# A change to a kernel

A Trainium2 kernel in raw Bass. Each change is traced through the code before it is run; then its result is given, and at the end why.

## The inputs

From the reference program:

~~~python
D_MODEL = 1024
BATCH = 1
SEQ = 1024
DEPTH = 1
DEC_BATCH = 8
DEC_SEQ = 1
PAST_LEN = 2048
PAGE_SIZE = 128
NSA_HEADS = 8
NSA_KV_HEADS = 2
NSA_HPG = NSA_HEADS // NSA_KV_HEADS
HEAD_DIM = 64
CMP_LEN = 32
CMP_STRIDE = 16
CMP_RATIO = CMP_LEN // CMP_STRIDE
CMP_HIDDEN = 256
SEL_BLOCK = 64
SEL_TOPK = 16
WINDOW = 512
Q_BLOCK = 128
SEL_BIG = 1e9
HG_HEADS = 4
HG_DK = 128
HG_DV = 128
HG_CHUNK = 64
REL_BUCKETS = 32
REL_MAX_DIST = 4096
D_FF = ((8 * D_MODEL // 3 + 127) // 128) * 128
CONV_W = 3
DN_ALPHA = (2.0 * DEPTH) ** 0.25
DN_BETA = (8.0 * DEPTH) ** -0.25
LN_EPS = 1e-5
NSA_QW = NSA_HEADS * HEAD_DIM
NSA_KVW = NSA_KV_HEADS * HEAD_DIM
HG_KW = HG_HEADS * HG_DK
HG_VW = HG_HEADS * HG_DV
IN_SIZES = (NSA_QW,) + (NSA_KVW,) * 6 + (3 * NSA_HEADS, HG_KW, HG_KW, HG_VW, HG_VW, 2 * D_MODEL)
D_IN = sum(IN_SIZES)
kernel_name = "nsa_hgrn2_parallel_deepnorm_adaln_step"
~~~

The reference program's inputs, by name, type and shape:

~~~text
x_prompt: float32 [1, 1024, 1024]
x_sample: float32 [8, 1, 1024]
cache_cmp_k: float32 [1, 160, 128, 2, 64]
cache_cmp_v: float32 [1, 160, 128, 2, 64]
cache_sel_k: float32 [1, 160, 128, 2, 64]
cache_sel_v: float32 [1, 160, 128, 2, 64]
cache_win_k: float32 [1, 8, 512, 2, 64]
cache_win_v: float32 [1, 8, 512, 2, 64]
state_hgrn: float32 [1, 8, 4, 128, 128]
state_ffn_conv: float32 [1, 8, 2, 2816]
page_table: int32 [8, 16]
c_prompt: float32 [1, 1024]
c_sample: float32 [8, 1024]
rel_table: float32 [32, 8]
hg_lower_bounds: float32 [2, 512]
w_ada: float32 [1, 1024, 6144]
b_ada: float32 [1, 6144]
w_in: float32 [1, 1024, 5400]
cmp_w1: float32 [1, 2, 2048, 256]
cmp_b1: float32 [1, 2, 256]
cmp_w2: float32 [1, 2, 256, 64]
cmp_b2: float32 [1, 2, 64]
cmp_pe: float32 [1, 2, 32, 64]
w_nsa_o: float32 [1, 512, 1024]
hg_norm_w: float32 [1, 128]
w_hg_o: float32 [1, 512, 1024]
w_out: float32 [1, 1024, 1024]
ln1_g: float32 [1, 1024]
ln1_b: float32 [1, 1024]
w_up: float32 [1, 1024, 2816]
w_gate: float32 [1, 1024, 2816]
conv_w: float32 [1, 3, 2816]
conv_b: float32 [1, 2816]
w_down: float32 [1, 2816, 1024]
ln2_g: float32 [1, 1024]
ln2_b: float32 [1, 1024]
~~~

## The kernel

This version passes the check below. Parts that the changes do not touch are left out, as marked.

~~~python
from contextlib import ExitStack
from collections import namedtuple
import math
import numpy as np
import concourse.bass as bass
from concourse import mybir
ALU = mybir.AluOpType
ACT = mybir.ActivationFunctionType
AX = mybir.AxisListType
F32 = mybir.dt.float32
F32R = mybir.dt.float32r
I32 = mybir.dt.int32
U32 = mybir.dt.uint32
P = 128
D = 1024
KD = D // P
L = 1024
NT = L // P
NB = 8
T = L + NB
# ... lines 21 to 34 left out
FF = 2816
FT = FF // P
# ... lines 37 to 88 left out
def build(nc, a, o):
# ... lines 90 to 92 left out
    def sem(name):
        if name in stores:
            return stores[name]
        held.append(nc.alloc_semaphore(name))
        return held[-1]
# ... lines 98 to 105 left out
    with ExitStack() as ctx:
        PS = ctx.enter_context(nc.psum_tensor("PS", [P, 8, 512], F32))
        m = {}
        m["ident"] = sb(ctx, "ident", [P, P])
# ... lines 110 to 116 left out
        m["x1"] = nc.dram_tensor("x1_rows", [T, D], F32)
# ... lines 118 to 120 left out
        with ExitStack() as left:
# ... lines 122 to 204 left out
            with hg:
# ... lines 206 to 218 left out
                m["E"], m["X"] = at("decays", [P, 3, L], 18592), at("X", [P, 3, L], 30880)
# ... lines 220 to 223 left out
                m["mix"] = at("mix", [P, KD, T], 33024)
                m["G1"] = at("merge_gate_1", [P, KD, T], 0)
# ... lines 226 to 232 left out
        m["h2l"] = sb(ctx, "part_lo_2", [P, KD, T], side="right")
        m["h2h"] = sb(ctx, "part_hi_2", [P, KD, T], side="right")
        def low(name, shape, offset, dt=F32):
            return nc.alloc_sbuf_tensor_at(name, shape, dt, offset=low0 + offset)
        m["ff_raw"] = low("w_raw", [P, 2, KD, 2 * P], 98976)
        m["ff_zu"], m["ff_zg"] = low("w_plain_up", [P, 2, 2, KD, P], 115360), low("w_plain_gate", [P, 2, 2, KD, P], 66048)
        for name, shape, offset in (("cw", [P, 4 * FT], low_at), ("decb", [P, FT, NB], low_at + 352), ("upl", [P, 2, FT], low_at + 1056)):
# ... lines 240 to 247 left out
    def __init__(self, eng, sem, n=0):
        self.eng, self.sem, self.n = eng, sem, n
# ... lines 250 to 259 left out
def modulation_and_norm(nc, a, o, m, PS, sem):
    ident, adaT, hTh, hTl, epsc, cT, bT, gsum = (m[x] for x in ("ident", "adaT", "hTh", "hTl", "epsc", "cT", "bT", "gsum"))
    w_dram = a["w_ada"][0].rearrange("(k p) n -> p k n", p=P)
    consts_in, c_in, x_in = sem("m_consts_in"), sem("m_c_in"), [sem("m_x_in0"), sem("m_x_in1")]
# ... lines 264 to 279 left out
    with ExitStack() as st:
# ... lines 281 to 284 left out
        hT = sb("hT", [P, KD, T])
# ... lines 286 to 294 left out
        def part(t, p):
            k, half = pieces[p]
            return t[:, :, L:T] if p == DECODE else t[:, k, 512 * half:512 * half + 512]
# ... lines 298 to 309 left out
        def _(sp):
# ... lines 311 to 320 left out
            sp.dma_start(x[:, 0:4, :], xs[:, 0:4, :]).then_inc(x_in[0], 16)
            block_in(0)
            block_in(1)
            sp.dma_start(x[:, 4:NT, :], xs[:, 4:NT, :]).then_inc(x_in[1], 16)
            sp.dma_start(x[0:NB, NT, :], a["x_sample"][:, 0, :]).then_inc(x_in[1], 16)
# ... lines 326 to 441 left out
        def _(v):
# ... lines 443 to 448 left out
            def normalized(x_part, mine):
                v.wait_ge(x_in[x_part], 16 * (x_part + 1))
# ... lines 451 to 468 left out
            def mods(pair):
                v.wait_ge(rowT_done, 2 * pair + 2)
                for q, t0 in enumerate((4 * pair, KD + 4 * pair)):
# ... lines 472 to 488 left out
            for n, p in enumerate(hi_dve):
# ... lines 490 to 514 left out
class SplitWeights:
    def __init__(self, nc, st, sem, name, width, placed=None):
        if placed is None:
            self.raw = st.enter_context(nc.sbuf_tensor(name + "_raw", [P, 2, 4, width], F32))
# ... lines 519 to 534 left out
    def low(self, pool, u, landed, cols=256):
        for s in range(2):
            pool.wait_ge(self.hi_done, 2 * u + s + 1)
            pool.wait_ge(self.raw_in[s], landed)
            k = slice(4 * s, 4 * s + 4)
            pool.tensor_tensor(r32(self.lo[:, u % 2, k, 0:cols]), self.raw[:, s, :, 0:cols], self.hi[:, u % 2, k, 0:cols],
                               ALU.subtract).then_inc(self.lo_done, 1)
    def ready(self, pe, u):
        pe.wait_ge(self.lo_done, 2 * u + 2)
def product(pe, out, left, right, tiles):
    for k in range(tiles):
        (lh, ll), (rh, rl) = left(k), right(k)
        for i, (x, y) in enumerate(((lh, rh), (lh, rl), (ll, rh))):
            last = pe.matmul(out, r32(x), r32(y), start=k + i == 0, stop=k == tiles - 1 and i == 2)
    return last
def products(pe, PS, events, weights, mm_done, even_read, odd_read, h_in=()):
    unit = -1
    for e, (u, left, right, rows, cols) in enumerate(events):
# ... lines 553 to 560 left out
W3 = T // 3
# ... lines 562 to 565 left out
def project_attention(nc, a, o, m, PS, sem):
    kv, qT, ksT, kwT, bg, ident = (m[x] for x in ("kv", "qT", "ksT", "kwT", "bg", "ident"))
    w_dram = a["w_in"][0].rearrange("(k p) n -> p k n", p=P)
    mm_done, spilled, weights = m["pa_mm"], sem("pa_spilled"), m["w_att"]
# ... lines 570 to 574 left out
    with ExitStack() as st:
# ... lines 576 to 578 left out
        for u, (z0, cols) in enumerate(units[:3]):
# ... lines 580 to 595 left out
        def _(sp):
            sp.dma_start(m["h_hi_dram"][:, :, :], m["hTh"][:, :, :]).then_inc(spilled, 16)
            sp.dma_start(m["h_lo_dram"][:, :, :], m["hTl"][:, :, :]).then_inc(spilled, 16)
            for u, (z0, cols) in enumerate(units):
# ... lines 600 to 626 left out
            for i, name in enumerate(("cmp_k", "cmp_v", "sel_k", "sel_v")):
# ... lines 628 to 632 left out
            for i, name in enumerate(("win_k", "win_v")):
# ... lines 634 to 716 left out
        def _(v):
# ... lines 718 to 728 left out
            for n, (dstT, c0, cols) in enumerate(((ksT, 0, 512), (ksT, 512, 512), (kwT, 0, 512), (kwT, 512, 512), (ksT, L, NB), (kwT, L, NB))):
                v.wait_ge(kT_done, n + 1)
                v.tensor_copy(dstT[:, c0:c0 + cols], PS[:, n, 0:cols]).then_inc(kT_read, 1)
def compress_and_decode(nc, a, o, m, PS, sem):
    ident, kcT, vc, kcTp, vcp, Qz, Qd, qT, rowsI, kv, ksT, kwT, bg, cp, da = (m[x] for x in (
        "ident", "kcT", "vc", "kcTp", "vcp", "Qz", "Qd", "qT", "rows", "kv", "ksT", "kwT", "bg", "cp", "da"))
# ... lines 735 to 766 left out
    with ExitStack() as st:
# ... lines 768 to 775 left out
        (blkmap, same, seqof, seqofT, headof, earlier, S, Z, SW, imp_ok, x3, mn, sm, coef, gd, PcT, imp, I, rank, smask, xn) = (da[x] for x in (
            "blkmap", "samegroup", "seqof", "seqof_t", "headof", "earlier", "S_sel", "first_scores", "S_win", "is_normal", "x3", "mins_dec",
            "sums_dec", "coef_dec", "gates_dec", "PcT", "imp", "imp_group", "rank_gt", "smask", "xn_dec"))
# ... lines 779 to 796 left out
        def _(sp):
            wa_dram = a["w_ada"][0].rearrange("(k p) n -> p k n", p=P)
            for n, ch in enumerate(LATE):
# ... lines 800 to 873 left out
        def _(pe):
# ... lines 875 to 933 left out
            def first_scores():
# ... lines 935 to 945 left out
                pe.matmul(PS[0:R, 3, 128:136], Qd[:, :], ksT[:, L:T], start=True, stop=True)
                pe.matmul(PS[0:R, 3, 136:144], Qd[:, :], kwT[:, L:T], start=True, stop=True)
# ... lines 948 to 995 left out
        def read_chunks(eng, odd, done):
            for k, (u, i, n, base) in enumerate(items):
# ... lines 998 to 1019 left out
        def read_keys(eng, odd, done):
            for k, (_, _, n, base) in enumerate(sel):
# ... lines 1022 to 1062 left out
        def _(v):
            own = Count(v, dve)
            for g in range(KV):
                r = slice(HD * g, HD * g + HD)
                q = qT[r, :, L:T].rearrange("p j b -> p b j")
# ... lines 1068 to 1188 left out
def decode_attention(nc, a, o, m, PS, sem):
    ident, kv, vc, Qz, rowsI, oT, da, cp = (m[x] for x in ("ident", "kv", "vc", "Qz", "rows", "oT", "da", "cp"))
# ... lines 1191 to 1212 left out
    (KwT, vw, seqof, S, Z, SW, x3, mn, sm, coef, gd, smask, PT, PTw, PcgT, XnT, xn, oR) = (da[x] for x in (
         "KwT", "vw_raw", "seqof", "S_sel", "first_scores", "S_win", "x3", "mins_dec", "sums_dec", "coef_dec", "gates_dec", "smask",
         "PT_dec", "PTw_dec", "PcgT", "XnT", "xn_dec", "o_rows_dec"))
# ... lines 1216 to 1233 left out
    def tensor(pe):
# ... lines 1235 to 1265 left out
        for i, (c0, cols) in enumerate(rev_pieces):
# ... lines 1267 to 1305 left out
    def scalar(act):
# ... lines 1307 to 1321 left out
        for n, (c0, cols) in enumerate(rev_pieces):
            act.wait_ge(rev_mm, n + 1)
            act.activation(revS[:, c0:c0 + cols], PS[0:HEADS, rev_bank[n % 2], 0:cols], ACT.Copy).then_inc(rev_read, 1)
    def vector(v):
# ... lines 1326 to 1365 left out
        for g in range(KV):
            r = slice(HD * g, HD * g + HD)
            src = PS[r, 7, 0:2 * P].rearrange("p (b h) -> p b h", h=32)[:, :, HPG * g:HPG * g + HPG]
            v.tensor_copy(oT[r, :, L:T], src.rearrange("p b j -> p j b")).then_inc(o_done, 1)
    return Programs(sync, gpsimd, tensor, scalar, vector)
def prompt_attention(nc, a, o, m, PS, sem):
    ident, kv, ksT, kwT, bg, kcTp, vcp, qT, oT = (m[x] for x in ("ident", "kv", "ksT", "kwT", "bg", "kcTp", "vcp", "qT", "oT"))
    assert L // SELB <= TOPK
# ... lines 1374 to 1382 left out
    for n, (j, i) in enumerate(steps):
# ... lines 1384 to 1399 left out
    with ExitStack() as st:
# ... lines 1401 to 1408 left out
        S_, W_, C_ = 0, L, L + WIN + P
        SW = L + WIN + 2 * P
        S = sb("scores", [P, 2, KV, SW])
# ... lines 1412 to 1456 left out
        def _(pe):
# ... lines 1458 to 1487 left out
            def transposes(n, g):
# ... lines 1489 to 1491 left out
                for G in of[n, g]:
                    bank_free(G)
                    for k, (kind, key) in enumerate(groups[G][1]):
# ... lines 1495 to 1508 left out
            def values(n):
# ... lines 1510 to 1516 left out
                for k, (kind, key) in enumerate(mine):
# ... lines 1518 to 1656 left out
def project_hgrn(nc, a, o, m, PS, sem, at, keep):
    iv, ohT, qh, kk, lf, fd, qd, kd, ident = (m[x] for x in ("iv", "ohT", "qh", "kk", "lf", "fd", "qd", "kd", "ident"))
# ... lines 1659 to 1662 left out
    mm_done, even_read, odd_read, lb_in, lb_mm, lb_ready, lb_exp, dve, sig_done, f_ready, ln_done = (sem("ph_" + x) for x in (
        "mm_done", "even_read", "odd_read", "lb_in", "lb_mm", "lb_ready", "lb_exp", "dve", "sig_done", "f_ready", "ln_done"))
    with ExitStack() as st:
# ... lines 1666 to 1676 left out
        for u, (out, h) in enumerate(heads):
# ... lines 1678 to 1772 left out
        def _(pool):
# ... lines 1774 to 1780 left out
            for J in range(3):
                pool.wait_ge(exp_done, J + 1)
                parts_over(pool)
                pool.tensor_tensor(pair_halves(X[:, J], J)[0], pair_halves(E[:, J], J)[0], pair_halves(kk[:, 0, 0:L], J)[0], ALU.mult)\
                    .then_inc(mul_done, 1)
        @block.vector
        def _(v):
            own = Count(v, dve)
            def first_difference(J):
                b0, b1 = pair_halves(lf[:, 0, 0:L], J)
# ... lines 1791 to 1809 left out
            for e in range(1, NEV, 2):
# ... lines 1811 to 1813 left out
                if e == ends[5] - 1:
# ... lines 1815 to 1819 left out
                    own(v.tensor_copy(fd[:, :, :], lf[:, :, L:T]))
                    own.wait()
                    v.tensor_copy(kd[:, :, :], kk[:, :, L:T]).then_inc(f_ready, 1)
                if e == ends[6] - 1:
                    v.wait_ge(even_read, ends[5] // 2)
                    v.wait_ge(odd_read, ends[5] // 2)
                    v.tensor_copy(qd[:, :, :], qh[:, :, L:T])
                h = (e - ends[6] - 3) // 2
                if 0 <= h < HH:
# ... lines 1829 to 1832 left out
                    if h == HH - 1:
                        v.wait_ge(scan_done, NT * HH)
                        v.tensor_scalar(nref[:, :, :], lf[:, :, 0:L].rearrange("p h (c n) -> p h c n", n=P)[:, :, :, P // 2 - 1], -1.0, None, ALU.mult)\
# ... lines 1836 to 1842 left out
                if e > ends[LAST - 1] + 3 and e % 2:
                    J = (e - ends[LAST - 1] - 4) // 2
                    v.wait_ge(exp_done, J + 1)
                    v.tensor_tensor(pair_halves(X[:, J], J)[1], pair_halves(E[:, J], J)[1], pair_halves(qh[:, 0, 0:L], J)[1], ALU.mult)\
# ... lines 1847 to 1854 left out
        last = act.activation(E[:, slot, q:q + 64], lf[:, h, q:q + 64], ACT.Exp, bias=nref[:, h, c:c + 1])
    return last
def hgrn_and_merge(nc, a, o, m, PS, sem, at):
    ident, iv, ss, qh, kk, lf, fd, qd, kd, eend, S, epsc, ohT = (m[x] for x in (
        "ident", "iv", "ss", "qh", "kk", "lf", "fd", "qd", "kd", "eend", "state", "epsc", "ohT"))
# ... lines 1860 to 1873 left out
    o_hi, o_low, mm_done, first, second, mixed = (sem("mx_" + x) for x in ("o_hi", "o_low", "mm_done", "first", "second", "mixed"))
# ... lines 1875 to 1878 left out
    with ExitStack() as st:
        E, X = m["E"], m["X"]
        Qb = at("Qb", [P, 2, L], 43168)
# ... lines 1882 to 1974 left out
        def _(pool):
            for x in range(2):
                pool.memset(att[:, x, :, :], 0.0).then_inc(att_zero, 1)
            for J in range(AHEAD, jobs):
# ... lines 1979 to 1982 left out
                q, k = qh[:, h, 0:L], kk[:, h, 0:L]
# ... lines 1984 to 2010 left out
        def _(pe):
# ... lines 2012 to 2130 left out
            for e, (u, j, n, b) in enumerate(events):
# ... lines 2132 to 2146 left out
        def _(act):
            b_end = lf[:, :, 0:L].rearrange("p h (c n) -> p h c n", n=P)[:, :, :, P - 1]
# ... lines 2149 to 2155 left out
            def exponential(J):
# ... lines 2157 to 2167 left out
                elif w == 7:
                    products_done(act, J - 3)
                    act.activation(E[:, J % 3, :], lf[:, h, 0:L], ACT.Exp).then_inc(exp_done, 1)
# ... lines 2171 to 2200 left out
            for e, (u, j, n) in enumerate(gates):
# ... lines 2202 to 2237 left out
        def _(v):
            own = Count(v, dve)
            def diff(J):
                h, w = divmod(J, 9)
                products_done(v, J - 3)
                b0, b1 = pair_halves(lf[:, h, 0:L], w)
# ... lines 2244 to 2248 left out
            def multiply(J):
# ... lines 2250 to 2255 left out
                keys = kk[:, h, 0:L]
                k_then_q = bass.AP(keys.tensor, keys.offset, [list(keys.ap[0]), [2 * half, NT << w], [half - T, 2], [1, half]])
# ... lines 2258 to 2337 left out
            d = ohT[:, :, L:T]
# ... lines 2339 to 2347 left out
            for e, (u, j, n, b) in enumerate(events):
# ... lines 2349 to 2356 left out
def plain_group(pe, PS, place, w, hh, hl, half):
    c0 = T // 2 * half
    for k in range(KD):
        for i, (wt, ht) in enumerate(((w[:, 0], hh), (w[:, 0], hl), (w[:, 1], hh))):
            for c in range(2):
                last = pe.matmul(PS[:, 2 * place + c, 0:T // 4], r32(wt[:, k, :]), r32(ht[:, k, c0 + T // 4 * c:c0 + T // 4 * c + T // 4]),
                                 start=k + i == 0, stop=k == KD - 1 and i == 2)
    return last
def output_projection(nc, a, o, m, PS, sem, low):
    ident, adaT, mix, epsc, x1, h2h, h2l, w_high, w_low = (m[x] for x in ("ident", "adaT", "mix", "epsc", "x1", "h2h", "h2l", "w_high", "w_low"))
    raw, zu, zg, cw, decb = (m[x] for x in ("ff_raw", "ff_zu", "ff_zg", "ff_cw", "ff_decb"))
    ff = m["ff_sems"]
    x_in, x1_out = ([sem(f"op_{x}{i}") for i in range(3)] for x in ("x_in", "x1_out"))
# ... lines 2370 to 2379 left out
    DQ = D // 4
    LO, HI = slice(0, 512), slice(512, D)
    with ExitStack() as st:
# ... lines 2383 to 2386 left out
        gr = low("gate_rows", [NB + 1, D], 61696)
# ... lines 2388 to 2398 left out
        decb2 = low("dec_tap", [P, FT, NB], 142176)
        old, cwR = low("conv_state_rows", [2 * NB, FF], 45312), low("conv_rows", [4 * FT, P], 141408)
# ... lines 2401 to 2409 left out
        def modulated(s):
            if s == DEC:
                hi, lo = (x[:, :, :].rearrange("p k (a n) -> p k a n", a=2)[:, :, :, L // 2:T // 2] for x in (h2h, h2l))
# ... lines 2413 to 2415 left out
        def _(sp):
            def load(s):
# ... lines 2418 to 2422 left out
                sp.dma_start(y[0:rows[s], s % 3, :], src).then_inc(x_in[s % 3], 16)
            def store(s):
# ... lines 2425 to 2428 left out
                sp.dma_start(x1[P * t:P * t + rows[s], :], y[0:rows[s], s % 3, :]).then_inc(x1_out[s % 3], 16)
            sp.dma_start(one[:, :], a["c_prompt_row"][:, :]).then_inc(one_in, 16)
            sp.dma_start(old[:, :], a["state_ffn_conv"][0].rearrange("b j f -> (b j) f")).then_inc(k_in, 16)
            sp.dma_start(cwR[0:3 * FT, :], a["conv_w"][0].rearrange("j (f p) -> (j f) p", p=P)).then_inc(k_in, 16)
            sp.dma_start(cwR[3 * FT:4 * FT, :], a["conv_b"][0].rearrange("(f p) -> f p", p=P)).then_inc(k_in, 16)
# ... lines 2434 to 2452 left out
        def _(pe):
# ... lines 2454 to 2459 left out
            def quarter_rows(s, quarter):
                half = quarter // 2
                for k in range(4 * (quarter % 2), 4 * (quarter % 2) + 4):
                    if half == 0 and k % 4 == 0:
                        pe.wait_ge(mix_lo, s + 1 if s else k // 4 + 1)
                    for i, (x_, w_) in enumerate(passes(s, k, slice(512 * half, 512 * half + 512))):
                        last = pe.matmul(PS[:, pair(s) + half, :], r32(x_), r32(w_), start=k + i == 0, stop=k == KD - 1 and i == 2)
                return last
            def gate_row():
                pe.wait_ge(one_in, 16)
                pe.wait_ge(gr_read, 1)
                for half in range(2):
                    last = pe.matmul(PS[:, 6 + half, :], one[:, :], gr[:, 512 * half:512 * half + 512], start=True, stop=True)
                last.then_inc(gb_mm, 1)
            def constants(part):
                if part == 0:
                    pe.wait_ge(k_in, 16 * 3)
                    pe.transpose(PS[:, 4, 0:4 * FT], cwR[:, :], ident[0:4 * FT, 0:4 * FT])
                for f in range(FT // 2 * part, FT // 2 * part + FT // 2):
# ... lines 2479 to 2481 left out
            def decode_rows(s):
                pe.wait_ge(xd_ready, 1)
                for k in range(KD):
                    for i, w_ in enumerate((w_high, w_low)):
                        for q in range(4):
                            last = pe.matmul(PS[32 * q:32 * q + NB, pair(s), 0:DQ], xd[:, k, :], w_[k][:, DQ * q:DQ * q + DQ],
                                             start=k + i == 0, stop=k == KD - 1 and i == 1)
                return last
            def transpose(s):
                r = rows[s]
                pe.wait_ge(norm2_done, s + 1)
                if s >= 2:
                    pe.wait_ge(h2_done, s - 1)
                    if s - 2 == LASTS:
                        pe.wait_ge(h2_half, 1)
                for k in range(KD):
                    out = PS[:, 4 + pair(s) + k // 4, P * (k % 4):P * (k % 4) + r] if s != DEC else PS[:, 4 + pair(s), NB * k:NB * k + NB]
                    last = pe.transpose(out, z[0:r, P * k:P * k + P], ident[0:r, 0:r])
                last.then_inc(tr_done, 1)
# ... lines 2501 to 2619 left out
        def _(v):
# ... lines 2621 to 2624 left out
            v.tensor_copy(xd[:, :, :], mix[:, :, L:T]).then_inc(xd_ready, 1)
# ... lines 2626 to 2628 left out
            v.tensor_copy(gr[:, :], PS[0:NB + 1, 4:6, :].rearrange("p a n -> p (a n)")).then_inc(gr_read, 1)
# ... lines 2630 to 2653 left out
            def residual_norm(s):
# ... lines 2655 to 2658 left out
                v.wait_ge(x_in[s % 3], 16 * (s // 3 + 1))
                if s == DEC:
                    for q in range(1, 4):
                        v.tensor_copy(tm[:, DQ * q:DQ * q + DQ], PS[32 * q:32 * q + NB, pair(s), 0:DQ]).then_inc(dec_moved, 1)
                    v.wait_ge(dec_moved, 3)
                v.tensor_tensor(tm, tm, gr[0:NB, :] if s == DEC else gB[:, :], ALU.mult).then_inc(gated, 1)
# ... lines 2665 to 2679 left out
            for s in range(LASTS):
# ... lines 2681 to 2683 left out
                if s == 0:
                    v.wait_ge(k_mm, 1)
                    v.tensor_copy(cw[:, :], PS[:, 4, 0:4 * FT]).then_inc(k_read, 1)
                    v.wait_ge(k_read, 1)
                    old_ps = PS[:, 5, 0:16 * FT].rearrange("p (f b j) -> p f b j", f=FT, b=NB)
                    taps = [cw[:, FT * j:FT * j + FT, None].to_broadcast([P, FT, NB]) for j in range(4)]
# ... lines 2690 to 2716 left out
GROUPS = 8 * PLAIN
UNITS = FT - 2 * PLAIN
HALF, QUART, TOK = T // 2, T // 4, L // 2
LAST_SUM = GROUPS + 7 * UNITS
ACT_BLOCKS, DOWN_BLOCKS = 7, FT // 2
def ffn(nc, a, o, m, PS, sem, low):
    ident, adaT, epsc, x1, h2h, h2l = (m[x] for x in ("ident", "adaT", "epsc", "x1", "h2h", "h2l"))
    raw, zu, zg, cw, decb, upl = (m["ff_" + x] for x in ("raw", "zu", "zg", "cw", "decb", "upl"))
    raw_in, mm_done, z_hi, z_lo = (m["ff_sems"][x] for x in ("raw_in", "mm_done", "z_hi", "z_lo"))
    NP = FT // 2
    X, Y, Z = (PS[:, 2 * s:2 * s + 2, 0:QUART] for s in range(3))
    SETS = (X, Y, Z, PS[:, 6:8, 0:QUART])
    CONV, DEC_BANK = 6, 7
# ... lines 2730 to 2732 left out
    DQ = D // 4
    P1, P6, P5, P7, P2, P4, P3 = range(7)
    D1, D2, D6, D5, D7, D3, D4 = range(7)
    with ExitStack() as st:
# ... lines 2737 to 2739 left out
        ring = low("w_ring", [P, 5, 2, 4, P], 66048)
        sw = low("w_sums", [P, 3, 4, P], 86528)
        su = low("out_sums", [P, 3, HALF], 92672)
        as0, as1 = low("act_sums_first", [P, 4, TOK], 86528), low("act_sums", [P, 4, TOK], 115360)
        wdT = low("w_down_sums", [P, 4, 512], 123552)
# ... lines 2745 to 2752 stand in the diff
        drow, misc, rows3 = low("dec_row", [P, D], 127648), low("dec_y", [P, D], 131744), low("gate_row_dec", [P, D], 135840)
        st6 = low("stats3", [P, 2, 2, 6], 141440)
        mv, sd, nb = low("mv3", [P, 2, 2], 141536), low("sd3", [P, 2], 141568), low("minus_mean", [P, 2], 141600)
        one = low("prompt_row_f", [NB + 1, P], 142016)
        act_dram = nc.dram_tensor("act_blocks", [ACT_BLOCKS, P, NP, TOK], F32)
        sum_dram = nc.dram_tensor("w_down_blocks", [4, P, NP, 512], F32)
        (drained, conv0, conv_done, gelu_done, cv_done, actd_done, as_done, kept, t_done, t_hi, t_lo, w_s, w_hi, w_lo,
         s1_read, y_read, z_read, x_read, halo, upd_done, wd_in, wd_sums, wd_kept, dec_done, dve) = (
            sem("fu_" + x) for x in (
                "drained", "conv0", "conv_done", "gelu_done", "cv_done", "actd_done", "as_done", "kept", "t_done", "t_hi", "t_lo", "w_s",
                "w_hi", "w_lo", "s1_read", "y_read", "z_read", "x_read", "halo", "upd_done", "wd_in", "wd_sums", "wd_kept", "dec_done", "dve"))
        (p_hi, a_lo, b_lo, down_done, copied, added, one_in, x_in, xd_in, g2_in, b2_in, tr_new, new_read, tr_last, last_read, gr_mm, gr_read,
         gb_mm, gb_read, dec_read, gated, dec_res, res_done, g2_copied, stat_done, std_done, rec_done, norm_done, pool_own, scaled,
         high_scaled, high_shifted) = (
            sem("fd_" + x) for x in (
                "p_hi", "a_lo", "b_lo", "down_done", "copied", "added", "one_in", "x_in", "xd_in", "g2_in", "b2_in", "tr_new", "new_read",
# ... lines 2769 to 2779 stand in the diff
        def up_all(i, h):
            return two(up[:, i, h, 2:HALF + 2])
        def cv_all(i, h):
            return two(cv[:, i, h, :])
# ... lines 2784 to 2827 left out
        def _(sp):
# ... lines 2829 to 2837 left out
            def keep(p):
                sp.wait_ge(cv_done, 4 * p + 4)
# ... lines 2840 to 2843 left out
            def load_down(j):
                if j:
                    sp.wait_ge(wd_sums, 4 * j)
                    sp.wait_ge(dec_done, 2 * j)
# ... lines 2848 to 2850 left out
            def keep_down(j):
                sp.wait_ge(wd_sums, 4 * j + 4)
                sp.dma_start(sum_dram[:, :, j, :].rearrange("i p n -> p i n"), wdT[:, :, :]).then_inc(wd_kept, 16)
            def down_operands(w):
                p, j = divmod(w, NP)
                if w >= 4:
                    sp.wait_ge(p_hi, w - 3)
                    sp.wait_ge(b_lo, w - 3)
                    if w - 4 >= 6:
                        sp.wait_ge(a_lo, w - 9)
                else:
                    sp.wait_ge(w_lo, q_of(FT - 1, P4) + 1)
                if p < 2 or p == D4:
                    sp.wait_ge(kept, 48 * (j + 1))
                else:
                    sp.wait_ge(kept, 48 * NP)
                sp.dma_start(draw[w % 4][:, 0, :], act_dram[p, :, j, :]).then_inc(p_in[w % 4], 16)
                if p in (D1, D2, D3):
                    f, c = {D1: (0, 0), D2: (1, 0), D3: (1, 1)}[p]
                    src = down_dram[:, 2 * j + f, 512 * c:512 * c + 512]
                else:
                    if p == D6:
                        sp.wait_ge(wd_kept, 16 * NP)
                    src = sum_dram[{D6: 0, D5: 1, D7: 2, D4: 3}[p], :, j, :]
                sp.dma_start(draw[w % 4][:, 1, :], src).then_inc(p_in[w % 4], 16)
            sp.dma_start(one[:, :], a["c_prompt_row"][:, :]).then_inc(one_in, 16)
            load(3)
            sp.dma_start(o["ffn_conv_s"][0, :, 0, :], a["state_ffn_conv"][0, :, 1, :]).then_inc(new_stored, 16)
# ... lines 2879 to 2885 left out
            keep_down(0)
# ... lines 2887 to 2889 left out
            keep_down(1)
            load(8)
            load(9)
            keep_down(2)
            for p in range(4, NP):
# ... lines 2895 to 2899 left out
                if p < NP - 1:
                    keep_down(p - 1)
            for w in range(4):
                down_operands(w)
            keep_down(NP - 2)
            load_down(NP - 1)
# ... lines 2906 to 2933 stand in the diff
                    sp.wait_ge(high_shifted, 1)
                if n >= 2:
                    sp.wait_ge(stored[n % 2], 16 * (n // 2))
                if t < NT:
                    sp.dma_start(o["y_p"][0, P * t:P * t + P, :], xr[:, t, :]).then_inc(stored[n % 2], 16)
# ... lines 2939 to 2946 stand in the diff
        def _(pe):
            def plain(p, gate, i, h, place):
                w = (zu, zg)[gate][:, i]
                pe.wait_ge(z_lo, 4 * p + 2 * gate + i + 1)
# ... lines 2951 to 2955 left out
            pe.wait_ge(cv_done, 1)
            plain(0, 1, 0, 1, 2)
            pe.wait_ge(cv_done, 2)
# ... lines 2959 to 2963 left out
            pe.wait_ge(cv_done, 3)
            plain(1, 0, 0, 1, 2)
            pe.wait_ge(cv_done, 4)
# ... lines 2967 to 2975 left out
            def dec(j):
                pe.wait_ge(wd_in, 16 * (j + 1))
                pe.wait_ge(actd_done, j + 1)
                for i in range(2):
                    for q in range(4):
                        last = pe.matmul(PS[32 * q:32 * q + NB, DEC_BANK, 0:DQ], actd[:, 2 * j + i, :], wdr[:, i, DQ * q:DQ * q + DQ],
                                         start=j + i == 0, stop=j == NP - 1 and i == 1)
                    last.then_inc(dec_done, 1)
            def block_product(u, pos, out, first):
# ... lines 2985 to 2988 left out
                for k in range(4):
                    for i, (w, h) in enumerate(((hi, hh), (hi, hl), (lo, hh))):
# ... lines 2991 to 2994 left out
            for u in range(2 * PLAIN, FT):
# ... lines 2996 to 2999 left out
                else:
                    pe.wait_ge(cv_done, gate_at(p - 1, (0, 0)))
# ... lines 3002 to 3004 left out
                else:
                    pe.wait_ge(cv_done, gate_at(p - 1, (1, 0)))
# ... lines 3007 to 3011 left out
                else:
                    pe.wait_ge(cv_done, gate_at(p - 1, (0, 1)))
# ... lines 3014 to 3021 left out
                if n == 0:
                    pe.wait_ge(t_lo, 8)
                    pe.wait_ge(cv_done, 4 * PLAIN)
# ... lines 3025 to 3029 left out
            def down_unit(w, t, first, last_j):
                s = slots[w % 12]
                for i, (x, y) in enumerate(((0, 1), (0, 3), (2, 1))):
# ... lines 3033 to 3035 left out
            def operands(w):
                pe.wait_ge(b_lo, w + 1)
                if w >= 6:
                    pe.wait_ge(a_lo, w - 5)
# ... lines 3040 to 3061 stand in the diff
                        last = pe.matmul(PS[:, 4 + half, :], one[:, :], gr[:, 512 * half:512 * half + 512], start=True, stop=True)
                    last.then_inc(gb_mm, 1)
            pe.wait_ge(cv_done, gate_at(NP - 1, (0, 0)))
            for p in range(7):
# ... lines 3066 to 3071 stand in the diff
                elif p == D5:
                    pe.wait_ge(added, 4)
                elif p == D7:
                    pe.wait_ge(copied, 8)
# ... lines 3076 to 3079 left out
                bank0, first = (4 if p in (D2, D5, D3) else 0), p in (D1, D2, D5)
                if p < D4:
                    for j in range(NP):
                        w = d_of(p, j)
                        operands(w)
                        for t in range(4):
                            if w == 0 and t == 2:
                                pe.wait_ge(cv_done, gate_at(NP - 1, (1, 0)))
                            last = down_unit(w, bank0 + t, first and j == 0, j == NP - 1)
                        last.then_inc(down_done, 1)
                        if w == 0:
                            pe.wait_ge(cv_done, 4 * NP)
# ... lines 3092 to 3100 left out
        def _(act):
            def drain(p, i, h, n, place):
                act.wait_ge(mm_done, n)
                if p:
                    act.wait_ge(conv_done, conv_at(p - 1, (i, h)))
                    act.wait_ge(upd_done, p)
# ... lines 3107 to 3112 left out
            def first_tap(p, i, h):
                f = 2 * p + i
                dst = cv[:, i, h, 0:TOK] if p < PLAIN else PS[:, CONV, :]
                if p == PLAIN and (i, h) == (0, 0):
                    act.wait_ge(cv_done, 4 * PLAIN)
# ... lines 3118 to 3132 left out
                act.activation(dst, up[:, i, h, 0:TOK], ACT.Identity, bias=cw[:, 3 * FT + f:3 * FT + f + 1],
                               scale=cw[:, f:f + 1]).then_inc(conv0, 1)
            def gelu(p, i, h):
# ... lines 3136 to 3138 left out
                else:
                    act.wait_ge(kept, 48 * p)
                    act.activation(cv[:, i, h, 0:TOK], PS[:, CONV, :], ACT.Gelu_apprx_tanh).then_inc(gelu_done, 1)
# ... lines 3142 to 3159 left out
                    act.wait_ge(mm_done, 14 if q < 3 else 16)
                act.activation(r32(ring[:, (q + 4) % 5, 0]), w_block(u, pos), ACT.Copy).then_inc(w_hi, 1)
            def down_high(w):
                raw_landed(act, w)
                if w < 6:
# ... lines 3165 to 3178 stand in the diff
            drain(0, 0, 0, 1, 0)
            drain(0, 1, 0, 2, 1)
            first_tap(0, 0, 0)
            first_tap(0, 1, 0)
            gelu(0, 0, 0)
# ... lines 3184 to 3217 left out
            for u in range(2 * PLAIN, FT):
                p, gate = u // 2, u % 2
                for pos in range(7):
                    if pos == P1:
# ... lines 3222 to 3224 left out
                        else:
                            act.wait_ge(cv_done, gate_at(p - 1, (1, 0)))
                        act.activation(two(su[:, 0, :]), X, ACT.Copy).then_inc(s1_read, 1)
                    if pos == P2 and not gate:
                        act.wait_ge(mm_done, sums(u, P2))
                        act.wait_ge(upd_done, p)
# ... lines 3231 to 3240 left out
                        gelu(p, 1, 1)
                        first_tap(p, 0, 1)
                    if gate and pos == P1:
                        gelu(p, 0, 1)
                    if u == FT - 1 and pos >= P5 and pos <= P2:
# ... lines 3246 to 3251 stand in the diff
                    act.activation(acc[:, x, half, :], PS[:, bank, :], ACT.Copy).then_inc(copied, 1)
            for w in range(6, 7 * NP):
                down_high(w)
                p, j = divmod(w, NP)
                if j == NP - 1 and p - 1 in (D1, D6, D5):
# ... lines 3257 to 3259 left out
            act.activation(PS[:, DEC_BANK, :], g2[:, HI], ACT.Copy).then_inc(g2_copied, 1)
            for n, t in enumerate(TILES):
                q, b = ROW[t], n % 2
                y = xr[:, t, :] if t < NT else dec_y
# ... lines 3264 to 3268 left out
        def _(pool):
# ... lines 3270 to 3306 left out
            def down_sums(j):
                pool.wait_ge(wd_in, 16 * (j + 1))
                if j:
                    pool.wait_ge(wd_kept, 16 * j)
# ... lines 3311 to 3328 left out
            for u in range(2 * PLAIN, FT):
# ... lines 3330 to 3345 left out
            def down_low(w):
                pool.wait_ge(p_hi, w + 1)
                raw_landed(pool, w)
                s, d = slots[w % 12], draw[w % 4]
                if w < 6:
                    pool.tensor_tensor(r32(s[:, 2:4, :]), d[:, :, :], s[:, 0:2, :], ALU.subtract).then_inc(b_lo, 1)
                else:
                    pool.tensor_tensor(r32(s[:, 3, :]), d[:, 1, :], s[:, 1, :], ALU.subtract).then_inc(b_lo, 1)
            def gate_half(t, half, ready):
                pool.wait_ge(added, ready)
                pool.wait_ge(gb_read, 1)
                pool.tensor_tensor(acc[:, t, half, :], acc[:, t, half, :], gB[:, 512 * half:512 * half + 512], ALU.mult).then_inc(gated, 1)
# ... lines 3358 to 3364 stand in the diff
                if p == D4 and 1 <= j <= 4:
                    gate_half(3 + j, 1, 4 + j)
            for t in range(4):
                gate_half(t, 1, 8 + t + 1)
            pool.wait_ge(g2_in, 16)
            pool.wait_ge(b2_in, 16)
            for n, t in enumerate(TILES):
                q = ROW[t]
                y = xr[:, t, :] if t < NT else dec_y
# ... lines 3374 to 3386 left out
        def _(v):
# ... lines 3388 to 3391 left out
            def taps(p, i, h):
                f = 2 * p + i
                c = cv[:, i, h, 0:TOK] if p < PLAIN else PS[:, CONV, :]
# ... lines 3395 to 3397 left out
                own(v.scalar_tensor_tensor(cv[:, i, h, TOK:HALF], up[:, i, h, HALF - 2:HALF + 2], cw[:, 2 * FT + f:2 * FT + f + 1],
                                           decb[:, f, NB // 2 * h:NB // 2 * h + NB // 2], ALU.mult, ALU.add))
                own.then(v.scalar_tensor_tensor(c, up[:, i, h, 1:TOK + 1], cw[:, FT + f:FT + f + 1], c, ALU.mult, ALU.add))
                v.scalar_tensor_tensor(c, up[:, i, h, 2:TOK + 2], cw[:, 2 * FT + f:2 * FT + f + 1], c, ALU.mult, ALU.add).then_inc(conv_done, 1)
            def ups(p):
                own(v.tensor_copy(upl[:, :, 2 * p:2 * p + 2].rearrange("p j f -> p f j"), up[:, :, 1, TOK:TOK + 2]))
                v.tensor_copy(upd[:, 2 * p:2 * p + 2, :].rearrange("p f (h n) -> p f h n", h=2), up[:, :, :, TOK + 2:HALF + 2]).then_inc(upd_done, 1)
            def plain_gate(p, i, h, n, place):
                v.wait_ge(mm_done, n)
                v.wait_ge(gelu_done, gelu_at(p, (i, h)))
                v.tensor_tensor(cv_all(i, h), cv_all(i, h), SETS[place], ALU.mult).then_inc(cv_done, 1)
            def act_sums(p):
                v.wait_ge(cv_done, 4 * p + 4)
# ... lines 3411 to 3486 left out
            for u in range(2 * PLAIN, FT):
# ... lines 3488 to 3509 left out
                else:
# ... lines 3511 to 3513 left out
                    v.tensor_tensor(cv_all(1, 1), cv_all(1, 1), u3, ALU.mult).then_inc(cv_done, 1)
                    v.wait_ge(mm_done, sums(u, P2))
                    v.tensor_tensor(cv_all(0, 0), cv_all(0, 0), X, ALU.mult).then_inc(cv_done, 1)
                    v.wait_ge(mm_done, sums(u, P4))
                    own.then(v.tensor_tensor(Y, Y, s1, ALU.add))
                    v.tensor_tensor(cv_all(1, 0), cv_all(1, 0), Y, ALU.mult).then_inc(cv_done, 1)
                    v.wait_ge(mm_done, sums(u, P3))
                    own.then(v.tensor_tensor(Z, Z, u2, ALU.add))
                    v.wait_ge(gelu_done, gelu_at(p, (0, 1)))
                    v.tensor_tensor(cv_all(0, 1), cv_all(0, 1), Z, ALU.mult).then_inc(cv_done, 1)
                    act_sums(p)
# ... lines 3525 to 3533 stand in the diff
                v.tensor_tensor(r32(slots[w % 12][:, 2, :]), draw[w % 4][:, 0, :], slots[w % 12][:, 0, :], ALU.subtract).then_inc(a_lo, 1)
            def add(t, half, bank, count):
                v.wait_ge(copied, count)
                v.tensor_tensor(acc[:, t, half, :], acc[:, t, half, :], PS[:, bank, :], ALU.add).then_inc(added, 1)
            residuals = Count(v, res_done)
# ... lines 3539 to 3566 stand in the diff
            v.tensor_copy(gB[:, :], PS[:, 4:6, :].rearrange("p a n -> p (a n)")).then_inc(gb_read, 1)
            v.wait_ge(gr_read, 1)
            own(v.tensor_copy(dec_gate, gr[0:NB, :]))
            v.wait_ge(dec_read, 4)
            own.wait()
            own.then(v.tensor_tensor(dec_row, dec_row, dec_gate, ALU.mult))
            for w in range(12, 7 * NP):
                down_low(w)
# ... lines 3575 to 3586 left out
            def statistics(n, t, half):
                y = xr[:, t, 512 * half:512 * half + 512] if t < NT else dec_y[:, 512 * half:512 * half + 512]
                own(v.bn_stats(st6[ROW[t], n % 2, half, :], y))
            def scale_high(n, t):
                q = ROW[t]
                y = xr[:, t, HI] if t < NT else dec_y[:, HI]
                v.wait_ge(norm_done, n + 1)
                v.tensor_tensor(y, y, PS[q, DEC_BANK, :], ALU.mult).then_inc(high_scaled, 1)
# ... lines 3595 to 3606 left out
            v.wait_ge(xd_in, 16)
            own.then(v.scalar_tensor_tensor(dec_y, dec_y, ALPHA, dec_row, ALU.mult, ALU.add))
# ... lines 3609 to 3614 left out
            for n, t in enumerate(TILES):
# ... lines 3616 to 3619 left out
                else:
                    v.wait_ge(down_done, NP * 6 + t - 3)
                    own.then(v.tensor_tensor(acc[:, t, 0, :], PS[:, t - 4, :], gB[:, LO], ALU.mult))
                    y = xr[:, t, LO]
                    residuals(v.scalar_tensor_tensor(y, y, ALPHA, acc[:, t, 0, :], ALU.mult, ALU.add))
# ... lines 3625 to 3631 left out
            v.tensor_tensor(xr[:, NT - 1, HI], xr[:, NT - 1, HI], b2[:, HI], ALU.add).then_inc(high_shifted, 1)
_OUTS = [
    ("y_p", (1, L, D)), ("y_s", (NB, 1, D)),
    ("cmp_k_p", (1, 1, L, KV, HD)), ("cmp_v_p", (1, 1, L, KV, HD)), ("sel_k_p", (1, 1, L, KV, HD)),
    ("sel_v_p", (1, 1, L, KV, HD)), ("win_k_p", (1, 1, WIN, KV, HD)), ("win_v_p", (1, 1, WIN, KV, HD)),
    ("hgrn_p", (1, 1, HH, DK, DV)), ("ffn_conv_p", (1, 1, 2, FF)),
    ("cmp_k_s", (1, NB, 1, KV, HD)), ("cmp_v_s", (1, NB, 1, KV, HD)), ("sel_k_s", (1, NB, 1, KV, HD)),
    ("sel_v_s", (1, NB, 1, KV, HD)), ("win_k_s", (1, NB, WIN, KV, HD)), ("win_v_s", (1, NB, WIN, KV, HD)),
    ("hgrn_s", (1, NB, HH, DK, DV)), ("ffn_conv_s", (1, NB, 2, FF)),
# ... lines 3641 to 3653 left out
~~~

## The check

Each version is built for the chip and then run in the instruction-level simulator with its race detector on. The run must end, and the outputs must be finite and agree with the reference within bounds. A version can fail by a data race, a semaphore race, a deadlock, NaN or inf, wrong values, a read of memory that it has not written, or a refusal by the build. The simulator fills memory that was never written with NaN and refuses most reads of bytes that still belong to an earlier tile.

## Change 1, to the kernel above

~~~diff
--- before.py
+++ after.py
@@ -2745,8 +2745,8 @@
         up = low("up_sb", [P, 2, 2, HALF + 2], 131744)
         upd = low("up_dec", [P, FT, NB], 140032)
         actd = low("act_dec", [P, FT, NB], 140736)
-        slots = [low(f"down_parts{i}", [P, 4, 512], 16512 * (i // 2) + 8192 * (i % 2) if i < 6 else 49536 + 8192 * (i - 6))
-                 for i in range(12)]
+        slots = [low(f"down_parts{i}", [P, 4, 512], x) for i, x in enumerate(
+            [16512 * (i // 2) + 8192 * (i % 2) for i in range(6)] + [49536 + 8192 * i for i in (3, 4, 5, 0, 1, 2)])]
         draw = [low(f"down_raw{i}", [P, 2, 512], 98976 + 4096 * i) for i in range(4)]
         acc, xr = low("down_sum", [P, NT, 2, 512], 143232), low("x1_rows_sb", [P, NT, D], 176000)
         gB, g2, b2 = low("gate_prompt_f", [P, D], 115360), low("ln2_g_sb", [P, D], 119456), low("ln2_b_sb", [P, D], 123552)
@@ -2769,11 +2769,12 @@
                 "tr_last", "last_read", "gr_mm", "gr_read", "gb_mm", "gb_read", "dec_read", "gated", "dec_res", "res_done", "g2_copied",
                 "stat_done", "std_done", "rec_done", "norm_done", "pool_own", "scaled", "high_scaled", "high_shifted"))
         p_in = [sem(f"fd_p_in{i}") for i in range(4)]
-        new_out = [sem(f"fd_new_out{i}") for i in range(2)]
+        new_out = sem("fd_new_out")
         new_stored, stored = sem("fu_stored"), [sem("fd_stored0"), sem("fd_stored1")]
         DR = slice(64, 64 + NB)
         dec_row, dec_gate, dec_y = drow[DR, :], rows3[DR, :], misc[DR, :]
-        newR, lastR, gr = misc[32:32 + NB, :], rows3[0:2 * FT, 0:P], drow[0:NB + 1, :]
+        newR = acc[0:NB, 4:8, :, :].rearrange("p t h n -> p (t h n)")[:, 0:FF]
+        lastR, gr = rows3[0:2 * FT, 0:P], drow[0:NB + 1, :]
         block = st.enter_context(nc.Block())
         def two(ap):
             return ap.rearrange("p (c n) -> p c n", c=2)
@@ -2906,28 +2907,28 @@
             for w in (4, 5):
                 down_operands(w)
             keep(NP - 1)
-            for w in (6, 7):
+            for w in range(6, NP * 7):
                 down_operands(w)
-            keep_down(NP - 1)
-            sp.wait_ge(mm_done, LAST_SUM)
-            sp.dma_start(xr[:, :, :], x1[0:L, :].rearrange("(t p) n -> p t n", p=P)).then_inc(x_in, 16)
-            for w in range(8, NP * 7):
-                down_operands(w)
-                if w == 8:
+                if w == 9:
+                    keep_down(NP - 1)
+                if w == 14:
+                    sp.wait_ge(new_read, 6)
+                    sp.dma_start(o["ffn_conv_s"][0, :, 1, :], newR).then_inc(new_out, 16)
+                    sp.wait_ge(last_read, 1)
+                    sp.dma_start(o["ffn_conv_p"][0, 0].rearrange("j (f p) -> (j f) p", p=P), lastR[:, :]).then_inc(new_stored, 16)
+                if 15 <= w < 15 + NT:
+                    t = w - 15
+                    sp.wait_ge(mm_done, LAST_SUM)
+                    sp.dma_start(xr[:, t, :], x1[P * t:P * t + P, :]).then_inc(x_in, 16)
+                if w == 23:
+                    sp.wait_ge(upd_done, NP)
+                    sp.dma_start(dec_y, x1[L:T, :]).then_inc(xd_in, 16)
+                if w == 24:
                     sp.wait_ge(wd_kept, 16 * NP)
                     sp.wait_ge(kept, 48 * NP)
                     sp.dma_start(g2[:, :], a["ln2_g"].to_broadcast([P, D])).then_inc(g2_in, 16)
+                if w == 26:
                     sp.dma_start(b2[:, :], a["ln2_b"].to_broadcast([P, D])).then_inc(b2_in, 16)
-                if 8 <= w < 14:
-                    n = w - 8
-                    f = min(FT, 4 * n + 4) - 4 * n
-                    sp.wait_ge(new_read, n + 1)
-                    sp.dma_start(o["ffn_conv_s"][0, :, 1, 512 * n:512 * n + P * f], newR[:, 512 * (n % 2):512 * (n % 2) + P * f]).then_inc(new_out[n % 2], 16)
-                if w == 16:
-                    sp.wait_ge(last_read, 1)
-                    sp.dma_start(o["ffn_conv_p"][0, 0].rearrange("j (f p) -> (j f) p", p=P), lastR[:, :]).then_inc(new_stored, 16)
-                    sp.wait_ge(upd_done, NP)
-                    sp.dma_start(dec_y, x1[L:T, :]).then_inc(xd_in, 16)
             for n, t in enumerate(TILES):
                 sp.wait_ge(scaled, n + 1)
                 if t == NT - 1:
@@ -2939,8 +2940,7 @@
                 else:
                     sp.dma_start(o["y_s"][:, 0, :], dec_y).then_inc(stored[n % 2], 16)
             sp.wait_ge(new_stored, 32)
-            for s in range(2):
-                sp.wait_ge(new_out[s], 48)
+            sp.wait_ge(new_out, 16)
             sp.wait_ge(stored[0], 16 * (NT // 2 + 1))
             sp.wait_ge(stored[1], 16 * (NT // 2))
         @block.tensor
@@ -3040,22 +3040,22 @@
             def between(w):
                 if w == 0:
                     dec(NP - 1)
-                if 1 <= w < 7:
-                    n = w - 1
-                    pe.wait_ge(upd_done, NP)
-                    if n:
-                        pe.wait_ge(new_read, n)
-                    for f in range(4 * n, min(FT, 4 * n + 4)):
-                        last = pe.transpose(PS[0:NB, CONV, P * (f % 4):P * (f % 4) + P], upd[:, f, :], ident[:, :])
-                    last.then_inc(tr_new, 1)
-                if w == 2:
-                    pe.transpose(PS[0:2 * FT, 4, 0:P], upl[:, :, :].rearrange("p j f -> p (j f)"), ident[:, :]).then_inc(tr_last, 1)
-                if w == 4:
-                    pe.wait_ge(last_read, 1)
+                if w in (1, 5):
+                    if w == 5:
+                        pe.wait_ge(new_read, 3)
+                        pe.transpose(PS[0:2 * FT, 6, 384:512], upl[:, :, :].rearrange("p j f -> p (j f)"), ident[:, :]).then_inc(tr_last, 1)
+                    else:
+                        pe.wait_ge(upd_done, NP)
+                    for n in range(3 * (w // 5), 3 * (w // 5) + 3):
+                        for f in range(4 * n, min(FT, 4 * n + 4)):
+                            last = pe.transpose(PS[0:NB, 4 + n % 3, P * (f % 4):P * (f % 4) + P], upd[:, f, :], ident[:, :])
+                        last.then_inc(tr_new, 1)
+                if w == 7:
+                    pe.wait_ge(new_read, 5)
                     for k in range(KD):
                         last = pe.transpose(PS[0:NB + 1, 4 + k // 4, P * (k % 4):P * (k % 4) + P], adaT[:, 5 * KD + k, :], ident[:, :])
                     last.then_inc(gr_mm, 1)
-                if w == 8:
+                if w == 9:
                     pe.wait_ge(one_in, 16)
                     pe.wait_ge(gr_read, 1)
                     for half in range(2):
@@ -3066,6 +3066,7 @@
                 if p == D2:
                     pe.wait_ge(gb_read, 1)
                     pe.wait_ge(new_read, 6)
+                    pe.wait_ge(last_read, 1)
                     pe.wait_ge(dec_read, 4)
                 elif p == D6:
                     pe.wait_ge(copied, 4)
@@ -3165,14 +3166,13 @@
                     act.wait_ge(mm_done, sums(FT - 1, (P6, P5, P7)[w // 2]))
                 elif w < 12:
                     act.wait_ge(mm_done, LAST_SUM)
-                    if w < 8:
+                    act.wait_ge(cv_done, 4 * NP)
+                    if w in (9, 10):
                         act.wait_ge(kept, 48 * NP)
                         act.wait_ge(actd_done, NP)
-                    if w in (7, 8):
+                    if w in (10, 11):
                         act.wait_ge(dec_done, FT)
                         act.wait_ge(wd_sums, 4 * NP)
-                    if w >= 10:
-                        act.wait_ge(cv_done, 4 * NP)
                 else:
                     act.wait_ge(down_done, w - 11)
                 act.activation(r32(slots[w % 12][:, 0:2, :]), draw[w % 4][:, :, :], ACT.Copy).then_inc(p_hi, 1)
@@ -3246,6 +3246,8 @@
                         down_high(2 * (pos - P5))
                         down_high(2 * (pos - P5) + 1)
             def copies(p):
+                if p == D5:
+                    act.wait_ge(new_out, 16)
                 for t in range(4):
                     act.wait_ge(down_done, NP * (p + 1))
                     bank, (x, half) = (t, (t, 0)) if p == D1 else (t, (t, 1)) if p == D6 else (4 + t, (4 + t, 1))
@@ -3358,7 +3360,7 @@
             for w in range(7 * NP):
                 down_low(w)
                 p, j = divmod(w, NP)
-                if w == 5:
+                if w == 7:
                     down_sums(NP - 1)
                 if p == D5 and 1 <= j <= 4:
                     gate_half(j - 1, 0, j)
@@ -3525,9 +3527,7 @@
             def new_rows(n):
                 cols = P * (min(FT, 4 * n + 4) - 4 * n)
                 v.wait_ge(tr_new, n + 1)
-                if n >= 2:
-                    v.wait_ge(new_out[n % 2], 16 * (n // 2))
-                v.tensor_copy(newR[:, 512 * (n % 2):512 * (n % 2) + cols], PS[0:NB, CONV, 0:cols]).then_inc(new_read, 1)
+                v.tensor_copy(newR[:, 512 * n:512 * n + cols], PS[0:NB, 4 + n % 3, 0:cols]).then_inc(new_read, 1)
             def down_low(w):
                 v.wait_ge(p_hi, w + 1)
                 raw_landed(v, w)
@@ -3539,28 +3539,26 @@
             def residual(t, half, count):
                 y = xr[:, t, 512 * half:512 * half + 512]
                 v.wait_ge(gated, count)
-                v.wait_ge(x_in, 16)
+                v.wait_ge(x_in, 16 * NT)
                 residuals(v.scalar_tensor_tensor(y, y, ALPHA, acc[:, t, half, :], ALU.mult, ALU.add))
             v.wait_ge(upd_done, NP)
-            new_rows(0)
+            for n in range(3):
+                new_rows(n)
+            down_low(6)
+            down_low(7)
+            v.wait_ge(dec_done, FT)
+            v.wait_ge(wd_kept, 16 * NP)
+            for q in range(4):
+                v.tensor_copy(dec_row[:, DQ * q:DQ * q + DQ], PS[32 * q:32 * q + NB, DEC_BANK, 0:DQ]).then_inc(dec_read, 1)
+            down_low(8)
+            for n in range(3, 6):
+                new_rows(n)
             v.wait_ge(tr_last, 1)
-            v.tensor_copy(lastR, PS[0:2 * FT, 4, 0:P]).then_inc(last_read, 1)
-            new_rows(1)
-            down_low(6)
-            new_rows(2)
-            down_low(7)
-            new_rows(3)
-            down_low(8)
-            new_rows(4)
-            v.wait_ge(wd_kept, 16 * NP)
+            v.tensor_copy(lastR, PS[0:2 * FT, 6, 384:512]).then_inc(last_read, 1)
+            down_low(9)
             v.wait_ge(gr_mm, 1)
             v.tensor_copy(gr, PS[0:NB + 1, 4:6, :].rearrange("p a n -> p (a n)")).then_inc(gr_read, 1)
-            down_low(9)
-            v.wait_ge(dec_done, FT)
-            for q in range(4):
-                v.tensor_copy(dec_row[:, DQ * q:DQ * q + DQ], PS[32 * q:32 * q + NB, DEC_BANK, 0:DQ]).then_inc(dec_read, 1)
             down_low(10)
-            new_rows(5)
             down_low(11)
             v.wait_ge(kept, 48 * NP)
             v.wait_ge(gb_mm, 1)
~~~

### Trace

1. Hunks in order.
 - `slots`: 6..11 permuted to byte offsets 74112, 82304, 90496, 49536, 57728, 65920.
 - `new_out`: one semaphore instead of two. `newR` moves from `misc[32:40]` into `acc[0:8, 4:8]`.
 - SP: one operand loop. `keep_down(NP-1)` after w=9, state stores at 14, eight `xr` loads at 15..22, `dec_y` at 23, `g2` at 24, `b2` at 26. The final wait becomes `new_out` 16.
 - PE `between`: row transposes at w=1 and 5 into banks 4, 5, 6; `upl` to bank 6 columns 384:512; gate row at 7; broadcast at 9. D2 gains a `last_read` wait.
 - ACT: the waits for w=6..11 are regrouped, and `copies(D5)` waits `new_out`.
 - Pool: `down_sums(NP-1)` after w=7.
 - DVE: reordered, with `x_in` at 16*NT.

2. Slot bytes. Does a moved slot land on live data? `ring` is 66048..86528, `sw` ..92672, `su` 92672..98864, `as0` 86528..94720. New slots 6, 7, 8 cover 74112..98688. The ring is read by PE, so `mm_done >= LAST_SUM` ends those reads. `su` is read by DVE, and `act.wait_ge(cv_done, 4 * NP)` now stands for every w in 6..11. `sw` feeds the ring parts that those same matmuls consumed.

3. `as0` no longer has a `kept` wait of `down_high` in front of it on ACT, since that `kept` moved to w=9. Is a DMA still reading it? `as0` is the "first" buffer and shares bytes with `sw` and `su`, which every later unit from `2 * PLAIN` rewrites. It must be out of use long before LAST_SUM. The selecting line is left out, so this rests on the layout.

4. Slots 9, 10, 11 cover 49536..74112. The declarations of `cv` and `wdr` are left out, but the removed waits show which bytes they guard: 49536 and 57728 had `kept` and `actd_done`; 57728 and 65920 had `dec_done` and `wd_sums`. The new code gives w=9,10 (49536, 57728) the first pair and w=10,11 (57728, 65920) the second. The guards follow the bytes exactly.

5. `newR` is at 143232 + 16384 = 159616, with 2816*4 = 11264 bytes, ending at 170880 inside `acc`. This area can lie over the right-hand `h2h`/`h2l`, which PE reads. The first write is `new_rows(0)` after `tr_new >= 1`, and that transpose follows the last block product on PE; the Trainium skill says matmuls complete in program order. DVE has also passed `mm_done` for the last P3 sum.

6. Who overwrites `newR`? D1 and D6 copies write `(t, 0)` and `(t, 1)` for t=0..3, which are rows 0..3. D5 writes `(4 + t, 1)`, and `act.wait_ge(new_out, 16)` precedes it. The final `acc[:, t, 0, :]` writes for t>=4 come after DVE has consumed D5 copies through `copied`. One DMA feeds `new_out`, so 16 means all landed. Shapes agree: [8, 2816] both sides.

7. PSUM, w=1. D1 uses banks 0..3. Banks 4, 5 were `Z` and 6 was `CONV`; after unit 0 PE runs `pe.wait_ge(cv_done, 4 * NP)`, and cv_done implies the gelu reads too. Transposes n=0,1,2 fill banks 4, 5, 6; DVE reads bank 4+n after `tr_new` n+1, while PE is already in the next bank. No shared bank × quadrant.

8. w=5: `pe.wait_ge(new_read, 3)` frees all three. `upl` goes to bank 6 columns 384:512, n=3 to bank 4, n=4 to bank 5, n=5 (f=20,21) to bank 6 columns 0:256. Could DVE read bank 6 for `lastR` while n=5 is written? DVE first does `new_rows(5)`, needing tr_new 6, the last PE write there. Transposes do not accumulate, so sharing a bank loses no sum.

9. w=7: `new_read` 5 means n=3 and n=4 (banks 4, 5) were read; DVE may still be in bank 6, which the gate row does not touch. w=9: `gr_read` 1 precedes the broadcast into 4, 5. D2 overwrites 4..7 only after `gb_read`, `new_read` 6, `last_read`, `dec_read` 4: every reader is named.

10. SBUF reuse. `wdT` is 123552..131744; `drow` (127648) and `b2` (123552) sit in it. DVE takes `wd_kept >= 16 * NP` before `dec_row`, and `gr` is later in the same queue. SP takes the same wait at w=24, before `g2` and `b2`. `lastR` uses rows3[0:44], `dec_gate` rows 64:72, so they are disjoint. `dec_y` still waits `upd_done`.

11. Deadlock by hand.
 - DVE `new_rows(0..2)` needs PE w=1, which needs b_lo 2 only.
 - `down_low(6)`, `(7)` need p_hi 7, 8; ACT there waits LAST_SUM and cv_done, both earlier.
 - `wd_kept` NP: SP passes `down_operands(9)` with p_hi 6, b_lo 6 and no a_lo (9-4 < 6), then wants wd_sums 44 from Pool, after its w=7, needing p_hi 8. No DVE action is needed beyond what has been done.
 - `new_rows(3..5)` needs PE w=5, b_lo 6.
 - `gr_mm` needs PE w=7 with a_lo 2, already given by `down_low(7)`.
 - `down_low(9)` precedes that wait; its ACT side waits `kept` and `actd_done`, and `keep(NP-1)` was issued before w=6.
 - `gr_read` then lets PE reach w=9 (a_lo 4 from `down_low(9)`).
 - SP w=10 needs a_lo 1, w=14 needs a_lo 5 from `down_low(10)`; raw 10, 11 are already loaded. ACT w=10 needs dec_done 22 and wd_sums 44, both produced. The chain finishes.

12. `x_in`: eight DMAs on one counter. An intermediate count would be ambiguous, but `v.wait_ge(x_in, 16 * NT)` asks for the full 128. Each load targets its own `xr[:, t]`, after `mm_done` LAST_SUM. `new_stored` still totals 32: the early state row and `lastR`.

13. Weighing. Each moved buffer has its guard at its new place and no wait cycle appears. The riskiest new access is `newR` in `acc`, closed by the PE order behind `tr_new` at the start and by `act.wait_ge(new_out, 16)` at the end. Remaining doubt lies in unprinted `as0`, `cv`, `wdr` lines. Forecast: the check is expected to pass.

Verdict before the run: it passes the check (chance of passing: 86 in 100).

### Result

The version passed the check. It also gave the right result on a Trainium2 chip.

## Why change 1 passed

A near version failed with a data race:

~~~text
PsumBankConflict: PSUM bank conflict (core 0): DVE READ(PS) and the earlier PE WRITE(PS) both use PSUM bank 6, partitions 0-31, and nothing orders them: the earlier instruction is PE instruction #12104 and engine DVE is only synchronized with PE instructions through #12103.
Prior Instruction I-20576 :  PE Matmult out=[dt.float32@PS_set+3456:[[4096, 44], [1, 128]]] in=[dt.float32@ident_set:[[128, 128], [1, 128]], dt.float32@ff_upl_14371_set:[[44, 128], [1, 44]]] start_tensor_calc=True stop_tensor_calc=True is_transpose=True tile_size=(128, 64) tile_position=(0, 0)  update:S[fd_tr_last]++1
[cut]
~~~

From that version to this one:

~~~diff
--- before.py
+++ after.py
@@ -3044,4 +3044,5 @@
                     if w == 5:
                         pe.wait_ge(new_read, 3)
+                        pe.transpose(PS[0:2 * FT, 6, 384:512], upl[:, :, :].rearrange("p j f -> p (j f)"), ident[:, :]).then_inc(tr_last, 1)
                     else:
                         pe.wait_ge(upd_done, NP)
@@ -3050,6 +3051,4 @@
                             last = pe.transpose(PS[0:NB, 4 + n % 3, P * (f % 4):P * (f % 4) + P], upd[:, f, :], ident[:, :])
                         last.then_inc(tr_new, 1)
-                if w == 5:
-                    pe.transpose(PS[0:2 * FT, 6, 384:512], upl[:, :, :].rearrange("p j f -> p (j f)"), ident[:, :]).then_inc(tr_last, 1)
                 if w == 7:
                     pe.wait_ge(new_read, 5)
~~~

The tightest place is PSUM bank 6 at `w == 5`. It holds two results: `upl` transposed into columns 384:512 and row chunk n=5 in columns 0:256. The bank, not the columns, is what must be ordered: the Trainium skill says engines sharing a bank × quadrant collide even at disjoint columns. DVE reads the bank in `new_rows(5)` after `v.wait_ge(tr_new, n + 1)`, that is 6.

In this version the `upl` transpose is issued right after `pe.wait_ge(new_read, 3)`, ahead of n=3, 4 and 5. The sixth `tr_new` increment therefore follows every PE write to bank 6 before D2, and matmuls complete in program order by the skill. `tr_last` then only gates the `lastR` copy.

The near version issued that transpose after the loop. The message's `PS_set+3456` is 6·512+384, the `upl` target, with `fd_tr_last`. DVE was synchronized through #12103 and the transpose is #12104, so the DVE read of bank 6 in `new_rows(5)`, whose `tr_new` 6 comes from the transpose just before it, could overlap the write on partitions 0-31. `tr_last` was waited on only later. Moving the line up closes this. The simulator run and the chip run both passed this version; the near version on a chip: not run.

The trace in hindsight. Step 8 decided it: it places `upl` first in bank 6 and makes `tr_new` 6 "the last PE write there", the order the near version lacked. Its "Transposes do not accumulate" is stated by the skill for 1- and 2-byte elements; for the near version's transpose the message shows `start_tensor_calc=True`, so the new data overwrites.

Step 11 is false in "needs b_lo 2 only": `w == 1` also waits `upd_done` 11, and PE passed `cv_done` 44 after unit 0. Both come from earlier work, so the chain still finishes. Its other counts (44, 22, a_lo 1, 2, 4, 5) recount correctly.

Step 3 rested on layout because the `as0` selection is left out; step 4 inferred bytes from removed waits. The pass settles both doubts for the simulator.

To carry over. When two transposes with separate semaphores are packed into one PSUM bank, check that the first reader's wait follows every TensorE write to that bank and quadrant, not just the columns it reads, unless TensorE waits for that reader before the write.
